# A change to a kernel

A Trainium2 kernel in raw Bass. Each change is traced through the code before it is run; then its result is given, and at the end why.

## The inputs

From the reference program:

~~~python
D_MODEL = 2048
BATCH = 1
SEQ = 256
DEPTH = 1
DEC_BATCH = 8
DEC_SEQ = 8
PAST_LEN = 2048
PAGE_SIZE = 128
HEAD_DIM = 128
N_HEADS = D_MODEL // HEAD_DIM
N_KV_HEADS = 4
GROUP = N_HEADS // N_KV_HEADS
KV_W = N_KV_HEADS * HEAD_DIM
CMP_LEN = 32
CMP_STRIDE = 16
CMP_SUB = CMP_LEN // CMP_STRIDE
CMP_HID = HEAD_DIM
SLC_LEN = 64
SLC_TOP = 16
N_LOCAL_BLOCKS = 2
WINDOW = 512
WIN_BLK = 128
SLC_Q_CHUNK = 64
CONV_DIM = D_MODEL
CONV_W = 3
D_FF = 4 * D_MODEL
N_KV_KINDS = 4
RMS_EPS = 1e-6
NEG = -1e30
SCALE = HEAD_DIM ** -0.5
W_IN_SPLITS = (N_HEADS * HEAD_DIM,) + (KV_W,) * 6 + (3 * N_HEADS,) + (CONV_DIM,) * 3 + (D_MODEL,) * 2
W_IN_COLS = sum(W_IN_SPLITS)
kernel_name = "nsa_shortconv_gated_hybrid_step"
~~~

The reference program's inputs, by name, type and shape:

~~~text
x_prompt: float32 [1, 256, 2048]
x_sample: float32 [8, 8, 2048]
c_prompt: float32 [1, 2048]
c_sample: float32 [8, 2048]
cache_nsa_kv: float32 [1, 160, 128, 4, 4, 128]
page_table: int32 [8, 16]
state_win_kv: float32 [1, 8, 512, 2, 4, 128]
state_conv: float32 [1, 8, 2, 2048]
w_ada: float32 [1, 2048, 12288]
b_ada: float32 [1, 12288]
norm1_g: float32 [1, 2048]
norm2_g: float32 [1, 2048]
w_in: float32 [1, 2048, 15408]
w_cmp_k1: float32 [1, 4096, 128]
w_cmp_k2: float32 [1, 128, 128]
pe_cmp_k: float32 [1, 32, 128]
w_cmp_v1: float32 [1, 4096, 128]
w_cmp_v2: float32 [1, 128, 128]
pe_cmp_v: float32 [1, 32, 128]
conv_w: float32 [1, 3, 2048]
conv_b: float32 [1, 2048]
w_attn_proj: float32 [1, 2048, 2048]
w_conv_proj: float32 [1, 2048, 2048]
w_out: float32 [1, 2048, 2048]
w_mlp1: float32 [1, 2048, 8192]
w_mlp2: float32 [1, 8192, 2048]
normf_g: float32 [2048]
~~~

## The kernel

This version passes the check below. Parts that the changes do not touch are left out, as marked.

~~~python
import concourse.bass as bass
from concourse import mybir
from contextlib import ExitStack
F32 = mybir.dt.float32
F32R = mybir.dt.float32r
I32 = mybir.dt.int32
ALU = mybir.AluOpType
ACT = mybir.ActivationFunctionType
AX = mybir.AxisListType
ds = bass.ds
P = 128
D = 2048
KT = D // P
NPR = 256
NB, NSTEP = 8, 8
NSM = NB * NSTEP
NT = NPR + NSM
NSEQ = 1 + NB
NH, NKV, GRP, HD = 16, 4, 4, 128
KVW = NKV * HD
PAST = 2048
PAGE = 128
NPAGE = PAST // PAGE
WIN = 512
CLEN, CSTR = 32, 16
NC_S = PAST // CSTR - 1
NC_P = NPR // CSTR - 1
SLC = 64
NSB = PAST // SLC + 1
FF = 4 * D
EPS = 1e-6
NEG = -1e30
SCALE = HD ** -0.5
COL_Q, COL_KV, COL_G = 0, D, D + 6 * KVW
COL_U = COL_G + 3 * NH
COL_B, COL_C = COL_U + D, COL_U + 2 * D
COL_MA, COL_MC = COL_U + 3 * D, COL_U + 4 * D
T_CONV, T_MC, T_WC, T_MA, T_Q, T_KV = 0, 48, 64, 80, 96, 112
T_WA, T_WO, T_MLP, T_END = 136, 152, 168, 296
CH = KT // 2
POOL_STEPS = 18
CREDIT = 8
class Steps:
    def __init__(self, eng, sem, first=0):
        self.eng, self.sem, self.base, self.k, self.regs = eng, sem, first, 0, []
    def did(self, ins):
        ins.then_inc(self.sem, 1)
        self.k += 1
        return self
    def value(self):
        v = self.base + self.k
        for reg, per, k in self.regs:
            v = reg * per + v + k
        return v
    def wait(self):
        self.eng.wait_ge(self.sem, self.value())
    def enter(self, reg, per):
        self.regs.append((reg, per, self.k))
        self.k = 0
    def leave(self, times):
        reg, per, before = self.regs.pop()
        assert self.k == per, f"{self.sem}: {self.k} steps in an iteration, {per} stated"
        self.k = before + per * times
def build_step(nc, A):
    ctx = ExitStack()
    with ctx:
        def at(name, shape, offset, dt=F32):
            return nc.alloc_sbuf_tensor_at("sb_" + name, shape, dt, offset=offset)
        def sem(name):
            return ctx.enter_context(nc.semaphore(name))
        def dram(name, shape):
            return nc.dram_tensor("scratch_" + name, shape, F32, kind="Internal").ap()
        TOK = KT * NT * 4
        A_SMALL = 16512
        A_HI = A_SMALL + 11776
        A_LO = A_HI + TOK
        A_Q = A_LO + TOK
        A_KV = A_Q + TOK
        A_GA = A_KV + 24 * NT * 4
        A_MX = A_GA + TOK
        A_RING = A_MX + TOK + 256
        A_END = 229344
        used = [A_SMALL]
        def small(name, shape, dt=F32):
            n = 4
            for s in shape[1:]:
                n *= s
            o = used[0]
            used[0] = o + (n + 31) // 32 * 32
            assert used[0] <= A_HI, (name, used[0], A_HI)
            return at(name, shape, o, dt)
# ... lines 92 to 97 left out
        A_CS = used[0]
# ... lines 99 to 122 left out
        ga = at("ga", [P, KT, NT], A_GA)
        mx = at("mx", [P, KT, NT], A_MX)
        x0 = at("x0", [P, KT, NT], A_RING + 32768)
        x1 = at("x1", [P, KT, NT], A_GA)
# ... lines 127 to 132 left out
        A_CV = A_KV + TOK
# ... lines 134 to 150 left out
        KEYS = 2 * PAST + CSTR
        keyT_hi = at("keyT_hi", [P, 2, KEYS], A_HI + 65536, F32R)
        keyT_lo = at("keyT_lo", [P, 2, KEYS], A_HI + 65536 + 8 * KEYS, F32R)
        pages = at("pages", [P, 2, NPAGE, 2 * HD], A_RING)
        A_T = A_HI + 65536 + 16 * KEYS
# ... lines 156 to 161 left out
        A_P = A_RING
# ... lines 163 to 180 left out
        PT = at("PT_p", [P, 2, 4, P], A_P + 38400)
# ... lines 182 to 186 left out
        A_S = A_HI
# ... lines 188 to 190 left out
        k_new_all = at("k_new_all", [P, 16, NSM], A_RING + 16384)
        S_s = at("S_s", [P, PAST + NSTEP], A_RING + 24576)
        W_s = at("W_s", [P, WIN + NSTEP], A_RING + 24576 + 8224)
        C_s = at("C_s", [P, P], A_RING + 24576 + 8224 + 2080)
# ... lines 195 to 199 left out
        A_M = A_RING + 55328
# ... lines 201 to 224 left out
        bank = [ctx.enter_context(nc.psum_tensor(f"bank{i}", [P, 512], F32)) for i in range(8)]
# ... lines 226 to 235 left out
        vc_d = dram("vc", [NB, NC_S, NKV, P])
        x_d = dram("x", [P, KT, NT])
        g_d = dram("gates", [48, NSTEP, NB])
        s_rows = sem("start_rows_loaded")
        s_xrows = sem("x_rows_loaded")
        s_w1 = sem("compress_weights_loaded")
        s_const = sem("constants_made")
        s_tr = sem("start_transposes_done")
        s_prm = sem("start_rows_turned")
        s_x0 = sem("x_feature_major")
        s_ids = sem("page_ids_loaded")
        s_page = [sem("pair0_pages_loaded"), sem("pair1_pages_loaded")]
        s_w1_hi = sem("compress_weights_hi")
        s_w1_lo = sem("compress_weights_lo")
        s_kt_bank = sem("key_bank_filled")
        s_kt_hi = sem("key_bank_hi_copied")
# ... lines 252 to 287 left out
        s_dv = sem("dve_chain")
        s_xsp = sem("x_spilled")
        s_xadd = sem("x_tile_updated")
        s_xld = sem("x_back")
# ... lines 292 to 339 left out
        def banks_before(n, pc):
            return 2 * pc if isinstance(n, int) and n == 0 else n * 13 + 2 * pc - (3 if pc < 2 else 0)
        def prob_banks_before(b, last):
            return b * 13 + (10 if last else 14)
        def sample_steps(eng, step):
            step(None, 0, 0, True)
            with eng.Fori(0, NB // 2 - 1) as i:
                step(i * 2, i * 2 + 1, 1, True)
                step(i * 2 + 1, i * 2 + 2, 0, True)
            step(NB - 2, NB - 1, 1, False)
            step(NB - 1, None, 0, False)
        @block.sync
        def _(sp):
# ... lines 353 to 375 left out
            def load_pages(b):
                return [sp.value_load(page_ids[0:1, ds(b * NPAGE + pg, 1)], min_val=0, max_val=A["cache_nsa_kv"].shape[1] - 1)
                        for pg in range(NPAGE)]
            def unit_pages(b, u, page):
                kind, pair = u % 4 // 2, u % 2
                sp.wait_ge(s_kt_bank, b * 32 + 8 * u - 8 + 2 * CREDIT)
                for pg in range(NPAGE):
                    sp.dma_start(pages[:, pair, pg, :],
                                 cache[ds(page[pg], 1), :, kind, 256 * pair:256 * pair + 256].rearrange("a p n -> p (a n)")).then_inc(s_page[pair], 16)
            def ada_panel(b, p):
                sp.wait_ge(s_ada_pe, b * 6 + p - 1 + CREDIT)
                sp.dma_start(ada_raw[:, p % 2, :, :], w_ada[:, :, ds(b * 1536 + 256 * p, 256)]).then_inc(s_ada[p % 2], 16)
            def compress_loads(b, last):
                page = load_pages(b)
                for u in range(4):
                    if u == 2 and not last:
                        page = load_pages(b + 1)
                    if u < 2 or not last:
                        unit_pages(b, u + 2, page)
                    for p in ((2 * u + 2, 2 * u + 3) if u < (2 if last else 3) else ()):
                        ada_panel(b, p)
            sp.wait_ge(s_ids, 16)
            first = load_pages(0)
            unit_pages(0, 0, first)
            unit_pages(0, 1, first)
            sp.wait_ge(s_tr, 18)
            ada_panel(0, 0)
            ada_panel(0, 1)
            with sp.Fori(0, NB - 1) as b:
                compress_loads(b, False)
            compress_loads(NB - 1, True)
            sp.wait_ge(s_ada_pe, 6 * NB + CREDIT)
            sp.dma_start(x0[:, :, :], x_d).then_inc(s_xld, 16)
            sp.wait_ge(s_kt_bank, 32 * NB + 2 * CREDIT)
            def panel(t, src):
                slot = (t // 2) % 2 if isinstance(t, int) else t[1] // 2 % 2
                sp.wait_ge(s_lo, (2 * t if isinstance(t, int) else 2 * t[0] + 2 * t[1]) - 4 + CREDIT)
                sp.dma_start(raw[:, slot, :, :], src).then_inc(s_raw[slot], 16)
            def dense(t0, n, src):
                with sp.Fori(0, n // 4) as i:
                    for j in range(2):
                        panel((i * 4 + t0, 2 * j), src(i * 512 + 256 * j))
            with sp.Fori(0, 4) as i:
                for half in range(2):
                    for k, col in enumerate((COL_U, COL_C, COL_B)):
                        panel((i * 12 + T_CONV, 6 * half + 2 * k), w_in[:, :, ds(i * 512 + col + 256 * half, 256)])
# ... lines 422 to 471 left out
                        panel((f * 32 + i * 4 + T_MLP + 16, 2 * j),
                              w_mlp2[ds(f, 1), :, :, ds(i * 512 + 256 * j, 256)].rearrange("a p t n -> p (a t) n"))
            for tt in range(3):
                for done in s_fev:
                    sp.wait_ge(done, 2 * (tt + 1))
                if tt < 2:
                    sp.dma_start(A["out_y_prompt"][0, P * tt:P * tt + P, :], y_rows[:, tt % 2, :]).then_inc(s_out, 16)
                else:
                    sp.dma_start(A["out_y_sample"].rearrange("b s n -> (b s) n"), y_rows[0:NSM, 0, :]).then_inc(s_out, 16)
            sp.wait_ge(s_out, 16 * 3)
            sp.wait_ge(s_rowdma, 16 * NKV * (5 + NB))
            sp.wait_ge(s_win, 16 * (NB + 2))
        @block.gpsimd
        def _(pool):
            chain = Steps(pool, s_pool)
            chain.did(pool.memset(ident[:, :], 0.0))
            pool.memset(ones[:, :], 1.0).then_inc(s_const, 1)
            chain.wait()
            pool.affine_select(out=ident[:, :], in_=ident[:, :], compare_op=ALU.not_equal, fill=1.0, base=0,
                               pattern=[[-1, P]], channel_multiplier=1).then_inc(s_const, 1)
            pool.wait_ge(s_x0, 16)
            pool.dma_start(x_d, mx[:, :, :]).then_inc(s_xsp, 16)
            with pool.Fori(0, NB) as b:
                for kind in range(2):
                    for pair in range(2):
                        pool.wait_ge(s_cmp_ev, b * 4 + 2 * kind + pair + 1 + CREDIT)
                        pool.sem_inc(s_pass[2], 1)
                        if kind == 0:
                            pool.dma_start(kc_d[ds(b, 1), :, 2 * pair:2 * pair + 2, :].rearrange("a p h c -> p (a h) c"),
                                           kc_out[:, :, :]).then_inc(s_cmp_st[0], 16)
                        else:
                            pool.dma_start(vc_d[ds(b, 1), :, 2 * pair:2 * pair + 2, :].rearrange("a p h c -> p (a h) c"),
                                           vc_out[:, :, :]).then_inc(s_cmp_st[1], 16)
                        pool.wait_ge(s_cmp_st[kind], b * 32 + 16 * pair + 16)
                        pool.sem_inc(s_cmp_free[kind], 1)
            for b in range(NB):
                pool.dma_start(A["out_win_sample"][0, b, 0:WIN - NSTEP].rearrange("t k h d -> t (k h d)"),
                               A["state_win_kv"][0, b, NSTEP:WIN].rearrange("t k h d -> t (k h d)")).then_inc(s_win, 16)
            pool.wait_ge(s_gate, 5)
            pool.dma_start(g_d, gTs[:, :, :]).then_inc(s_gdma, 16)
            pool.wait_ge(s_gdma, 16)
            pool.dma_start(gate_s[:, :, :], g_d.rearrange("(r h) s b -> (h s) r b", r=3)).then_inc(s_gdma, 16)
# ... lines 514 to 545 left out
            def compressed(b, par):
                pool.dma_start(kc_s[:, par], kc_d[ds(b, 1)].rearrange("a p h c -> p (a h) c")).then_inc(s_cd[par], 16)
                pool.dma_start(vc_s[:, par], vc_d[ds(b, 1)].rearrange("a p h c -> p (a h) c")).then_inc(s_cd[par], 16)
# ... lines 549 to 568 left out
            pool.wait_ge(s_m, 16)
            pool.dma_start(x1[:, :, :], x_d).then_inc(s_xld1, 16)
            pool.wait_ge(s_fin, 4)
            pool.dma_start(A["out_conv_prompt"][0, 0].rearrange("j (t p) -> j t p", p=P), cs_rows[0:2]).then_inc(s_win, 16)
            pool.dma_start(A["out_conv_sample"][0].rearrange("b j (t p) -> (b j) t p", p=P), cs_rows[2:18]).then_inc(s_win, 16)
        @block.scalar
        def _(act):
# ... lines 576 to 578 left out
            act.sem_inc(s_sqt, CREDIT)
            act.sem_inc(s_rowfree, CREDIT)
            act.sem_inc(s_rev, CREDIT)
            act.sem_inc(s_ptev, CREDIT)
            act.sem_inc(s_ktev[0], CREDIT)
            act.wait_ge(s_w1, 64)
            for kind in range(2):
                act.activation(w1_hi[:, kind], w1[:, kind], ACT.Copy).then_inc(s_w1_hi, 1)
            for k in range(KT):
                act.wait_ge(s_tr, 3 + k)
                act.activation(mx[:, k, :], bank[2 + k % 4][:, 0:NT], ACT.Copy).then_inc(s_x0, 1)
                if k >= 4:
                    act.wait_ge(s_sqp0, k - 3)
                act.activation(sq_start[:, k % 4, :], bank[2 + k % 4][:, 0:NT], ACT.Square).then_inc(s_sq, 1)
            act.wait_ge(s_nsum, 2)
            act.activation(rbc[:, :], rbc[:, :], ACT.Sqrt).then_inc(s_nsum, 1)
            act.wait_ge(s_prm, 11)
            act.activation(cs[:, :, 0:NSEQ], cT[:, :, :], ACT.Silu).then_inc(s_silu, 1)
            act.wait_ge(s_w1_lo, 2)
            act.wait_ge(s_pe_b, 4)
            act.wait_ge(s_xsp, 16)
            act.activation(keyT_hi[:, :, 2 * PAST:KEYS], ident[:, 0:2 * CSTR].rearrange("p (a c) -> p a c", a=2), ACT.Copy).then_inc(s_w1_hi, 1)
            def keys_hi(b, u, f):
                act.wait_ge(s_kt_bank, b * 32 + 8 * u + f + 1 + 2 * CREDIT)
                act.wait_ge(s_cmp_h, b * 4 + u - 1 + CREDIT)
                act.activation(keyT_hi[:, u % 2, 512 * f:512 * f + 512], bank[f % 4][:, :], ACT.Copy).then_inc(s_kt_hi, 1)
            def compress_act(b, last):
                for u in range(4):
                    kind, pair = u // 2, u % 2
                    def ada_row_out(p):
                        act.wait_ge(s_ada_pe, b * 6 + p + 1 + CREDIT)
                        act.activation(ada_row[:, :], bank[7][:, 0:256], ACT.Copy).then_inc(s_ada_row, 1)
                    for f in range(8):
                        if f in (0, 4) and u < 3:
                            ada_row_out(2 * u + f // 4)
                        if f == 5:
                            act.wait_ge(s_cmp_h, b * 4 + u + 1 + CREDIT)
                            act.wait_ge(s_cmp_o, b * 4 + u + CREDIT)
                            act.activation(gelu[:, :].rearrange("p (h c) -> p h c", h=2),
                                           bank[4 + pair][:, 0:2 * P].rearrange("p (h c) -> p h c", h=2)[:, :, 0:NC_S], ACT.Gelu_apprx_tanh,
                                           bias=pe_col[:, kind:kind + 1]).then_inc(s_gelu, 1)
                        if not (last and u == 3):
                            keys_hi(b, u + 1, f)
            for f in range(8):
                keys_hi(0, 0, f)
            with act.Fori(0, NB - 1) as b:
                compress_act(b, False)
            compress_act(NB - 1, True)
            def root(n):
                act.wait_ge(s_nsum, 3 * n + 2)
                act.activation(rbc[:, :], rbc[:, :], ACT.Sqrt).then_inc(s_nsum, 1)
            def modulate_act(shift, n):
                for g in range(4):
                    act.wait_ge(s_zt, 4 * n + g + 1)
                    for k in range(4 * g, 4 * g + 4):
                        act.activation(act_hi[:, k, 0:NPR], sq[:, k, 0:NPR], ACT.Identity, bias=shift[:, k, 0:1])
                    act.activation(act_hi[:, 4 * g:4 * g + 4, NPR:NT], sq[:, 4 * g:4 * g + 4, NPR:NT], ACT.Copy).then_inc(s_z, 1)
            act.wait_ge(s_cmp_h, 4 * NB + CREDIT)
            modulate_act(ada[:, 0:KT, :], 0)
            def hi(i, per, t, ch):
                act.wait_ge(s_raw[(t // 2) % 2], i * (4 * per) + 16 * (t // 4 + 1))
                act.wait_ge(s_chunk, i * (2 * per) + 2 * t + ch - 3 + CREDIT)
                act.activation(w_hi[:, (2 * t + ch) % 4], raw[:, (t // 2) % 2, CH * ch:CH * ch + CH, P * (t % 2):P * (t % 2) + P],
                               ACT.Copy).then_inc(s_hi, 1)
            def dense_act(t0, n, evac, per=4, last=False, outer=None):
                def body(i, stop):
                    for j in range(per):
                        t = t0 + j
                        ahead = not (stop and j >= per - 2)
                        step = i if outer is None else outer * 8 + i
                        if ahead:
                            hi(step, 4 if outer is not None else per, t + 2, 0)
                        evac(i, j)
                        if ahead:
                            hi(step, 4 if outer is not None else per, t + 2, 1)
# ... lines 654 to 658 left out
            def tile_done(i, t, per=4):
                act.wait_ge(s_chunk, i * (2 * per) + 2 * t + 2 + CREDIT)
            for c in range(4):
                hi(0, 4, c // 2, c % 2)
            def ev_conv(i, j):
                if j % 6 >= 4:
                    m = 2 * (j // 6) + j % 2
                    act.wait_ge(s_ev, i * 12 + T_CONV + j + 1 + CREDIT)
                    fence()
                    act.activation(z_hi[:, ds(i * 4 + m, 1), :], z_sb[:, j % 2, :].unsqueeze(1), ACT.Copy).then_inc(s_z, 1)
# ... lines 669 to 671 left out
            def ev_to(dst, t0, func):
                def ev(i, j):
                    tile_done(i, t0 + j)
                    fence()
                    act.activation(dst[:, ds(i * 4 + j, 1), :], bank[j % 4][:, 0:NT].unsqueeze(1), func).then_inc(s_ev, 1)
                return ev
            act.wait_ge(s_zl, 16)
            dense_act(T_MC, 16, ev_to(mx, T_MC, ACT.Sigmoid))
            dense_act(T_WC, 16, lambda i, j: None)
            dense_act(T_MA, 16, ev_to(ga, T_MA, ACT.Sigmoid))
# ... lines 682 to 732 left out
                def keys_copy(pc):
                    for hd in range(0, NKV, 2):
                        act.wait_ge(s_ktr, n * 20 + 4 * pc + hd + 1 + 2 * CREDIT)
                        act.wait_ge(s_ssc, n * 6 + (pc if pc >= 2 else 0) + CREDIT)
                        act.activation(kT[:, pc % 2, hd, :], bank[0][:, :], ACT.Copy).then_inc(s_ktev[0], 1)
                def exps(br):
                    act.wait_ge(s_sm, b * 5 + 1 + br)
                    w, st = (S_s, W_s)[br], st2[1 - par]
                    act.activation(w[:, :], w[:, :], ACT.Exp, scale=SCALE, bias=st[:, 4 + br:5 + br],
                                   accum_out=st[:, 7 + br:8 + br]).then_inc(s_sexp, 1)
# ... lines 743 to 767 left out
            def split_act(src, wait_for):
                wait_for()
                for g in range(4):
                    act.activation(act_hi[:, 4 * g:4 * g + 4, :], src[:, 4 * g:4 * g + 4, :], ACT.Copy).then_inc(s_z, 1)
# ... lines 772 to 774 left out
            dense_act(T_WA, 16, lambda i, j: None)
            split_act(mx, lambda: act.wait_ge(s_m, 16))
            def ev_squares(norm, done):
                def ev(i, j):
                    act.wait_ge(s_xadd, i * 4 + j + 1 + done)
                    act.wait_ge(s_sqp, i * 4 + j - 2 + 17 * norm + CREDIT)
                    fence()
                    act.activation(sqt[:, j, :].unsqueeze(1), x1[:, ds(i * 4 + j, 1), :], ACT.Square).then_inc(s_sqt, 1)
                return ev
# ... lines 784 to 786 left out
            def mlp(f, last):
                def ev_hidden(i, j):
                    n = f * 32 + i * 4
                    act.wait_ge(s_chunk, n * 2 + 2 * (T_MLP + j) + 2 + CREDIT)
                    act.wait_ge(s_hid, f * 16 + i * 4 + j - 3 + CREDIT)
                    act.activation(rl[:, j, :], bank[j][:, 0:NT], ACT.Relu).then_inc(s_ev, 1)
                    act.wait_ge(s_ev, n + T_MLP + j + 1 + CREDIT)
                    fence()
                    act.activation(hid_hi[:, ds(i * 4 + j, 1), :], rl[:, j, :].unsqueeze(1), ACT.Square).then_inc(s_hidh, 1)
                dense_act(T_MLP, 16, ev_hidden, outer=f)
                dense_act(T_MLP + 16, 16, ev_squares(1, 64) if last else lambda i, j: None, outer=f, last=last)
# ... lines 798 to 815 left out
        def _(pe):
# ... lines 817 to 831 left out
            tr(bank[0][:, 288:320], rows[0:32, 6, :], ident[0:32, 0:32])
            tr(bank[0][:, 320:352], rows[0:32, 7, :], ident[0:32, 0:32]).then_inc(s_tr, 1)
            for k in range(3):
                last = tr(bank[1][:, P * k:P * k + P], rows[:, 3 + k, :], ident[:, :])
            last.then_inc(s_tr, 1)
            pe.wait_ge(s_w1, 64)
            pe.wait_ge(s_prm, 11)
# ... lines 839 to 845 left out
            def start_squares(k):
                pe.wait_ge(s_sq, k + 1)
                mm(bank[7][:, 0:NT], ones[:, :], sq_start[:, k % 4, :], start=(k == 0), stop=(k == KT - 1)).then_inc(s_sqp0, 1)
            for k in range(KT):
                if k >= 4:
                    pe.wait_ge(s_sq, k - 3)
                for tt in range(3):
                    n = P if tt < 2 else NSM
                    last = tr(bank[2 + k % 4][:, P * tt:P * tt + n], x_rows[0:n, tt, P * k:P * k + P], ident[0:n, 0:n])
                last.then_inc(s_tr, 1)
                if k == 2:
                    pe.wait_ge(s_pe_b, 2)
                    for kind in range(2):
                        last = mm(bank[6][:, 256 + kind:257 + kind], pe_rows[:, P * kind:P * kind + P], sel9[:, 0:1], start=True, stop=True)
                    last.then_inc(s_pe_b, 1)
                if k >= 2:
                    start_squares(k - 2)
            start_squares(KT - 2)
            start_squares(KT - 1)
            pe.wait_ge(s_sqp0, KT)
            pe.sem_inc(s_nsum, 1)
            pe.wait_ge(s_nsum, 2)
            pe.wait_ge(s_x0, 16)
            pe.wait_ge(s_silu, 1)
            pe.wait_ge(s_pe_b, 4)
            pe.wait_ge(s_w1_lo, 3)
            def keys_bank(b, u, f):
                kind, pair = u // 2, u % 2
                if f == 0:
                    pe.wait_ge(s_page[pair], b * (32 * NPAGE) + 16 * NPAGE * (kind + 1))
                pe.wait_ge(s_kt_ev, b * 32 + 8 * u + f - 3 + CREDIT)
                for pg in range(4):
                    last = tr(bank[f % 4][:, P * pg:P * pg + P], pages[:, pair, 4 * (f % 4) + pg, P * (f // 4):P * (f // 4) + P], ident[:, :])
                last.then_inc(s_kt_bank, 1)
            def compress_pe(b, last_one):
                def ada_prod(p):
                    pe.wait_ge(s_ada[p % 2], b * 48 + 16 * (p // 2) + 16)
                    pe.wait_ge(s_ada_ev, b * 6 + p + CREDIT)
                    for kk in range(4):
                        for g in range(4):
                            last = mm(bank[7][32 * g:32 * g + 32, 0:256], cs[:, 4 * kk + g, :], ada_raw[:, p % 2, 4 * kk + g, :],
                                      start=(kk == 0), stop=(kk == 3))
                    last.then_inc(s_ada_pe, 1)
                def ada_turn(p):
                    pe.wait_ge(s_ada_row, b * 6 + p + 1)
                    for half in range(2):
                        last = mm(bank[7][:, 16 * half:16 * half + NSEQ], ada_row[:, P * half:P * half + P], sel9[:, :], start=True, stop=True)
                    last.then_inc(s_ada_t, 1)
                for u in range(4):
                    kind, pair = u // 2, u % 2
                    if u < 3:
                        ada_prod(2 * u)
                    pe.wait_ge(s_kt_ev, b * 32 + 8 * u + 8 + CREDIT)
                    pe.wait_ge(s_gelu, b * 4 + u - 1 + CREDIT)
                    hout = bank[4 + pair][:, 0:2 * P]
                    for f in range(8):
                        for r in range(6 * f, min(6 * f + 6, CLEN)):
                            k_hi, k_lo = (k[:, pair, r:r + CSTR * (2 * P - 1) + 1:CSTR] for k in (keyT_hi, keyT_lo))
                            mm(hout, w1_hi[:, kind, r, :], k_hi, start=(r == 0), stop=False)
                            mm(hout, w1_lo[:, kind, r, :], k_hi, start=False, stop=False)
                            last = mm(hout, w1_hi[:, kind, r, :], k_lo, start=False, stop=(r == CLEN - 1))
                            if r == CLEN - 1:
                                last.then_inc(s_cmp_h, 1)
                        if not (last_one and u == 3):
                            keys_bank(b, u + 1, f)
                        if u < 3:
                            if f in (1, 5):
                                ada_turn(2 * u + f // 4)
                            elif f == 3:
                                ada_prod(2 * u + 1)
                    pe.wait_ge(s_gelu, b * 4 + u + 1 + CREDIT)
                    pe.wait_ge(s_cmp_ev, b * 4 + u + CREDIT)
                    if kind == 0:
                        last = mm(bank[6][:, 0:2 * NC_S], w2[:, 0, :], gelu[:, :], start=True, stop=True)
                    else:
                        for hh in range(2):
                            last = mm(bank[6][0:NC_S, P * hh:P * hh + P], gelu[:, NC_S * hh:NC_S * hh + NC_S], w2[:, 1, :],
                                      start=True, stop=True)
                    last.then_inc(s_cmp_o, 1)
            for f in range(8):
                keys_bank(0, 0, f)
            with pe.Fori(0, NB - 1) as b:
                compress_pe(b, False)
            compress_pe(NB - 1, True)
            def dense_pe(t0, n, x_hi, x_lo, per=4, outer=None, first=None, groups=0, after=lambda i, j: None):
                times = n // per
                if first is not None:
                    first()
                with pe.Fori(0, times) as i:
                    for j in range(per):
                        t = t0 + j
                        step = i * per if outer is None else outer * 32 + i * 4
                        pe.wait_ge(s_ev, step + t + 1 - 4 + CREDIT)
                        for ch in range(2):
                            pe.wait_ge(s_lo, step * 2 + 2 * t + ch + 1 + CREDIT)
                            if j == 0 and groups:
                                pe.wait_ge(s_h, groups - 2 + 2 * ch)
                            buf = (2 * t + ch) % 4
                            for k in range(CH):
                                kk = CH * ch + k
                                out = bank[t % 4][:, 0:NT]
                                mm(out, w_hi[:, buf, k, :], x_hi[:, kk, :], start=(kk == 0), stop=False)
# ... lines 948 to 985 left out
                def rows_turn(n):
                    tt, kg = n // 2, n % 2
                    if n >= 2:
                        pe.wait_ge(s_rev, h * 6 + n - 1 + CREDIT)
                    else:
                        pe.wait_ge(s_ptev, h * 10 + CREDIT)
                    pe.sem_inc(s_pass[1], 1)
                    rows_n = P if tt < 2 else NSM
                    k0, kn = (0, 4) if kg == 0 else (4, 2)
                    for k in range(kn):
                        last = tr(bank[n % 2][0:rows_n, P * k:P * k + P], kv_b[:, k0 + k, P * tt:P * tt + rows_n], ident[:, :])
                    last.then_inc(s_rtr, 1)
# ... lines 998 to 1020 left out
                def turn(u):
                    pe.wait_ge(s_exp, h * 24 + 2 * u + 10)
                    if u >= 2:
                        pe.wait_ge(s_ptev, h * 10 + u + 1 + CREDIT)
                    for k in ((0, 2) if u % 2 == 0 else (0, 1, 2, 3)):
                        last = tr(bank[u % 2][:, P * k:P * k + P], S_p[:, u, k // 2, P * (k % 2):P * (k % 2) + P], ident[:, :])
                    last.then_inc(s_pt, 1)
# ... lines 1028 to 1048 left out
            def sample_pe(b, n, par, more):
                def keys(pc):
                    slot = pc % 2 if pc < 4 else 2
                    if pc < 4:
                        pe.wait_ge(s_kd[slot], n * 128 + 64 * (pc // 2 + 1))
                    else:
                        pe.wait_ge(s_kd[2], n * 16 + 16)
                    for h in range(NKV):
                        pe.wait_ge(s_ktev[h % 2], banks_before(n, pc) + h // 2 + CREDIT)
                        for k in range(4):
                            last = tr(bank[h % 2][:, P * k:P * k + P], krow[:, slot, k, P * h:P * h + P], ident[:, :])
                        last.then_inc(s_ktr, 1)
                def scores(pc):
                    for eng in range(2):
                        pe.wait_ge(s_ktev[eng], banks_before(n, pc) + 2 + CREDIT)
                    pe.wait_ge(s_sev, n * 5 + (pc - 1 if pc >= 2 else 0) + CREDIT)
                    for h in range(NKV):
                        last = mm(bank[2 + pc % 2][32 * h:32 * h + 32, :], q_s[par][:, 32 * h:32 * h + 32], kT[:, pc % 2, h, :],
                                  start=True, stop=True)
                    last.then_inc(s_ssc, 1)
# ... lines 1069 to 1090 left out
                if b is not None:
                    for f in range(6):
# ... lines 1093 to 1097 left out
                        if f == 5:
                            tr(bank[1][0:NSTEP, 0:P], S_s[:, PAST:PAST + NSTEP], ident[:, :])
                            last = tr(bank[1][0:NSTEP, P:2 * P], W_s[:, WIN:WIN + NSTEP], ident[:, :])
                        last.then_inc(s_ptr, 1)
# ... lines 1102 to 1108 left out
                    def weigh(br, probs, values, start, stop):
                        for h in range(NKV):
                            last = mm(bank[5][32 * h:32 * h + 32, P * br:P * br + P], probs[:, 32 * h:32 * h + 32], values[:, P * h:P * h + P],
                                      start=start, stop=stop)
                        return last
# ... lines 1114 to 1138 left out
            def square_sums(norm):
                pe.wait_ge(s_zero, norm + 1)
                mm(bank[7][:, 0:NT], ones[:, :], sqt[:, 3, :], start=True, stop=False)
                def after(i, j):
                    pe.wait_ge(s_sqt, i * 4 + j + 16 * norm + CREDIT)
                    mm(bank[7][:, 0:NT], ones[:, :], sqt[:, (j - 1) % 4, :], start=False, stop=False).then_inc(s_sqp, 1)
                return after
            def square_sums_end(norm):
                pe.wait_ge(s_sqt, 16 * norm + 16 + CREDIT)
                mm(bank[7][:, 0:NT], ones[:, :], sqt[:, 3, :], start=False, stop=True).then_inc(s_sqp, 1)
                pe.wait_ge(s_sqp, 17 * norm + 17 + CREDIT)
                pe.sem_inc(s_nsum, 1)
# ... lines 1151 to 1153 left out
            def outer_first(taken, hidden=None):
                pe.wait_ge(s_ev, taken)
                if hidden is not None:
                    pe.wait_ge(s_hid, hidden)
                pe.sem_inc(s_pass[1], 1)
            def mlp(f, last):
                dense_pe(T_MLP, 16, act_hi, act_lo, outer=f, first=lambda: outer_first(f * 32 + T_MLP + CREDIT), groups=16)
                after = square_sums(1) if last else lambda i, j: None
                dense_pe(T_MLP + 16, 16, hid_hi, hid_lo, outer=f, after=after,
                         first=lambda: outer_first(f * 32 + T_MLP + 16 + CREDIT, f * 16 + 16 + CREDIT))
# ... lines 1164 to 1183 left out
        def _(dve):
# ... lines 1185 to 1187 left out
            V = nc.vector
            def seq(ins):
                step.did(ins)
                step.wait()
            dve.wait_ge(s_tr, 2)
            V.tensor_copy(params[:, :], bank[0][:, 0:112]).then_inc(s_prm, 1)
            V.tensor_copy(b_ada[:, :], bank[0][:, 128:224]).then_inc(s_prm, 1)
# ... lines 1195 to 1197 left out
            V.memset(peT[:, 64:96], 0.0).then_inc(s_prm, 1)
            V.tensor_copy(cT[:, :, 1:NSEQ], bank[1][:, 0:P].rearrange("p (b t) -> p t b", b=NB)).then_inc(s_prm, 1)
            for k in range(2):
                V.tensor_copy(prevT[:, 8 * k:8 * k + 8, :],
                              bank[1][:, P + P * k:2 * P + P * k].rearrange("p (r t) -> p r t", r=8)).then_inc(s_prm, 1)
            V.memset(cs[:, :, :], 0.0).then_inc(s_prm, 1)
            V.tensor_reduce(sel9[:, :], ident[:, :].rearrange("p (g s) -> p s g", g=4)[:, 0:NSEQ, :], AX.X, ALU.add).then_inc(s_prm, 1)
            def rstd(n):
                dve.wait_ge(s_nsum, 3 * n + 1)
                V.tensor_scalar(rbc[:, :], bank[7][:, 0:NT], 1.0 / D, EPS, ALU.mult, ALU.add).then_inc(s_nsum, 1)
                dve.wait_ge(s_nsum, 3 * n + 3)
                seq(V.reciprocal(rbc[:, :], rbc[:, :]))
            dve.wait_ge(s_pe_b, 1)
            V.tensor_copy(pe_rows[:, :], bank[6][:, 0:256]).then_inc(s_pe_b, 1)
            for kind in range(2):
                dve.wait_ge(s_w1_hi, kind + 1)
                V.tensor_tensor(w1_lo[:, kind], w1[:, kind], w1_hi[:, kind].bitcast(F32), ALU.subtract).then_inc(s_w1_lo, 1)
            dve.wait_ge(s_pe_b, 3)
            V.tensor_copy(pe_col[:, :], bank[6][:, 256:258]).then_inc(s_pe_b, 1)
            rstd(0)
            dve.wait_ge(s_w1_hi, 3)
            V.tensor_tensor(keyT_lo[:, :, 2 * PAST:KEYS], keyT_hi[:, :, 2 * PAST:KEYS].bitcast(F32), keyT_hi[:, :, 2 * PAST:KEYS].bitcast(F32),
                            ALU.subtract).then_inc(s_w1_lo, 1)
            def keys_lo(b, u, f):
                dve.wait_ge(s_kt_hi, b * 32 + 8 * u + f + 1)
                part = (slice(None), u % 2, slice(512 * f, 512 * f + 512))
                V.tensor_tensor(keyT_lo[part], bank[f % 4][:, :], keyT_hi[part].bitcast(F32), ALU.subtract).then_inc(s_kt_ev, 1)
            def compress_dve(b, last):
                for u in range(4):
                    kind, pair = u // 2, u % 2
                    def ada_out(p):
                        dve.wait_ge(s_ada_t, b * 6 + p + 1)
                        V.tensor_tensor(ada[:, ds(b * 12 + 2 * p, 2), :],
                                        bank[7][:, 0:32].rearrange("p (a c) -> p a c", a=2)[:, :, 0:NSEQ],
                                        b_ada[:, ds(b * 12 + 2 * p, 2)].unsqueeze(2).to_broadcast([P, 2, NSEQ]), ALU.add).then_inc(s_ada_ev, 1)
                    for f in range(8):
                        if not (last and u == 3):
                            keys_lo(b, u + 1, f)
                        if f in (2, 5) and u < 3:
                            ada_out(2 * u + f // 4)
                    dve.wait_ge(s_cmp_free[kind], b * 2 + pair + CREDIT)
                    dve.wait_ge(s_cmp_o, b * 4 + u + 1 + CREDIT)
                    if kind == 0:
                        V.tensor_copy(kc_out[:, :, :], bank[6][:, 0:2 * NC_S].rearrange("p (h c) -> p h c", h=2)).then_inc(s_cmp_ev, 1)
                    else:
                        V.tensor_copy(vc_out[:, :, :], bank[6][0:NC_S, 0:2 * P].rearrange("p (h d) -> p h d", h=2)).then_inc(s_cmp_ev, 1)
            for f in range(8):
                keys_lo(0, 0, f)
            with dve.Fori(0, NB - 1) as b:
                compress_dve(b, False)
            compress_dve(NB - 1, True)
            dve.wait_ge(s_ada_ev, 48 + CREDIT)
            dve.wait_ge(s_cmp_o, 4 * NB + CREDIT)
            sh1, sc1v, gt1, sh2, sc2v, gt2 = (ada[:, 16 * k:16 * k + 16, :] for k in range(6))
            def per_seq(v, k0, kn):
                return v[:, k0:k0 + kn, 1:NSEQ].unsqueeze(3).to_broadcast([P, kn, NB, NSTEP])
            def by_seq(x):
                return x.rearrange("p k (b s) -> p k b s", b=NB)
            def lo(i, per, t, ch):
                dve.wait_ge(s_hi, i * (2 * per) + 2 * t + ch + 1)
                buf = (2 * t + ch) % 4
                V.tensor_tensor(w_lo[:, buf], raw[:, (t // 2) % 2, CH * ch:CH * ch + CH, P * (t % 2):P * (t % 2) + P],
                                w_hi[:, buf].bitcast(F32), ALU.subtract).then_inc(s_lo, 1)
            def modulate(x, gain, shift, scale, n, z0, ready=None):
                seq(V.scalar_tensor_tensor(out=a_mul[:, :, :], in0=scale, scalar=1.0,
                                           in1=gain.unsqueeze(2).to_broadcast([P, KT, NSEQ]), op0=ALU.add, op1=ALU.mult))
                if ready is not None:
                    ready()
                def scaled(g):
                    k4 = slice(4 * g, 4 * g + 4)
                    h_s = sq[:, k4, NPR:NT]
                    seq(V.tensor_tensor(h_s, x[:, k4, NPR:NT], rbc[:, NPR:NT].unsqueeze(1).to_broadcast([P, 4, NSM]), ALU.mult))
                    seq(V.tensor_tensor(by_seq(h_s), by_seq(h_s), per_seq(a_mul, 4 * g, 4), ALU.mult))
                    V.tensor_tensor(by_seq(h_s), by_seq(h_s), per_seq(shift, 4 * g, 4), ALU.add)
                    for k in range(4 * g, 4 * g + 4):
                        last = V.scalar_tensor_tensor(out=sq[:, k, 0:NPR], in0=x[:, k, 0:NPR], scalar=a_mul[:, k, 0:1],
                                                      in1=rbc[:, 0:NPR], op0=ALU.mult, op1=ALU.mult)
                    last.then_inc(s_zt, 1)
                def low(g):
                    dve.wait_ge(s_z, z0 + g + 1)
                    for k in range(4 * g, 4 * g + 4):
                        V.scalar_tensor_tensor(out=act_lo[:, k, 0:NPR], in0=sq[:, k, 0:NPR], scalar=shift[:, k, 0:1],
                                               in1=act_hi[:, k, 0:NPR].bitcast(F32), op0=ALU.add, op1=ALU.subtract)
                    k4 = slice(4 * g, 4 * g + 4)
                    V.tensor_tensor(act_lo[:, k4, NPR:NT], sq[:, k4, NPR:NT], act_hi[:, k4, NPR:NT].bitcast(F32), ALU.subtract).then_inc(s_h, 1)
                scaled(0)
                scaled(1)
# ... lines 1285 to 1293 left out
                def body(i, stop):
                    for j in range(per):
                        t = t0 + j
                        ahead = not (stop and j >= per - 2)
                        base = i if outer is None else outer * 8 + i
                        if ahead:
                            lo(base, 4 if outer is not None else per, t + 2, 0)
                        evac(i, j)
                        if ahead:
                            lo(base, 4 if outer is not None else per, t + 2, 1)
# ... lines 1304 to 1311 left out
            def tile_done(i, t, per=4):
                dve.wait_ge(s_chunk, i * (2 * per) + 2 * t + 2 + CREDIT)
# ... lines 1314 to 1316 left out
            def ev_conv(i, j):
# ... lines 1318 to 1334 left out
                else:
# ... lines 1336 to 1346 left out
                    dve.wait_ge(s_z, i * 4 + 4 + 2 * (j // 6) + m + 1)
                    V.tensor_tensor(z_lo[:, ds(kt, 1), :], z_sb[:, m, :].unsqueeze(1), z_hi[:, ds(kt, 1), :].bitcast(F32), ALU.subtract).then_inc(s_zl, 1)
            dense_dve(T_CONV, 48, ev_conv, per=12, chain=40)
            dense_dve(T_MC, 16, lambda i, j: None)
            def ev_wc(i, j):
                tile_done(i, T_WC + j)
                kt = ds(i * 4 + j, 1)
                V.tensor_tensor(mx[:, kt, :], mx[:, kt, :], bank[j][:, 0:NT].unsqueeze(1), ALU.mult).then_inc(s_ev, 1)
            dve.wait_ge(s_ev, T_WC + CREDIT)
            dense_dve(T_WC, 16, ev_wc)
            dense_dve(T_MA, 16, lambda i, j: None)
            dve.wait_ge(s_gate, 1)
            V.tensor_tensor(gw_lo[:, :, :], gw[:, :, :], gw_hi[:, :, :].bitcast(F32), ALU.subtract).then_inc(s_gate, 1)
            dve.wait_ge(s_gate, 4)
            V.tensor_copy(gTs[:, :, :], gT[:, NPR:NT].rearrange("p (b s) -> p s b", b=NB)).then_inc(s_gate, 1)
# ... lines 1362 to 1371 left out
            def bundle(h):
                V.tensor_scalar(q_b[:, :, :], qo[:, ds(h * GRP, GRP), 0:NPR], 1.0, None, ALU.mult).then_inc(s_bun, 1)
                V.tensor_scalar(kc_b[:, :], kc_p[:, ds(h, 1), :].rearrange("p a c -> p (a c)"), 1.0, None, ALU.mult).then_inc(s_bun, 1)
                V.tensor_scalar(kv_b[:, :, :], kv[:, :, :].rearrange("p (k h) t -> p k h t", h=NKV)[:, :, ds(h, 1), :].rearrange("p k a t -> p k (a t)"),
                                1.0, None, ALU.mult).then_inc(s_bun, 1)
# ... lines 1377 to 1414 left out
                def store(w):
                    dve.wait_ge(s_otr, h * 8 + w + 1)
                    V.tensor_scalar(qo[:, ds(h * GRP + w // 2, 1), P * (w % 2):P * (w % 2) + P],
                                    bank[7 - w % 2][:, 0:P].unsqueeze(1), 1.0, None, ALU.mult).then_inc(s_oev, 1)
# ... lines 1419 to 1459 left out
            def new_rows(n, par):
                V.tensor_scalar(q_s[par][:, :].rearrange("p (h s) -> p h s", h=NH), qo[:, :, ds(n * NSTEP + NPR, NSTEP)], 1.0, None, ALU.mult).then_inc(s_new, 1)
                V.tensor_scalar(knew[par][:, :, :], k_new_all[:, :, ds(n * NSTEP, NSTEP)], 1.0, None, ALU.mult).then_inc(s_new, 1)
            new_rows(0, 0)
            def sample_dve(b, n, par, more):
                bst, nst = st2[1 - par], st2[par]
                def keys_out(pc):
                    for hd in range(1, NKV, 2):
                        dve.wait_ge(s_ktr, n * 20 + 4 * pc + hd + 1 + 2 * CREDIT)
                        dve.wait_ge(s_ssc, n * 6 + (pc if pc >= 2 else 0) + CREDIT)
                        V.tensor_copy(kT[:, pc % 2, hd, :], bank[1][:, :]).then_inc(s_ktev[1], 1)
                def scores_out(pc):
                    dve.wait_ge(s_ssc, n * 6 + 1 + pc + 1 + CREDIT)
                    if pc < 4:
                        V.tensor_tensor(S_s[:, 512 * pc:512 * pc + 512].rearrange("p (n k) -> p n k", k=SLC),
                                        bank[2 + pc % 2][:, :].rearrange("p (n k) -> p n k", k=SLC),
                                        selb[:, 8 * pc:8 * pc + 8].unsqueeze(2).to_broadcast([P, 8, SLC]), ALU.add).then_inc(s_sev, 1)
                    else:
                        V.tensor_tensor(W_s[:, 0:WIN], bank[2][:, :], mask_w[:, 0:WIN], ALU.add).then_inc(s_sev, 1)
                def bias(br):
                    w = (S_s, W_s)[br]
                    seq(V.tensor_reduce(bst[:, 1 + br:2 + br], w[:, :], AX.X, ALU.max))
                    V.tensor_scalar(bst[:, 4 + br:5 + br], bst[:, 1 + br:2 + br], -SCALE, None, ALU.mult).then_inc(s_sm, 1)
# ... lines 1483 to 1510 left out
                if n is not None:
                    seq(V.tensor_tensor(S_s[:, PAST:PAST + NSTEP], bank[4][:, P:P + NSTEP], mask_n[:, :], ALU.add))
                    seq(V.tensor_tensor(W_s[:, WIN:WIN + NSTEP], bank[4][:, P + NSTEP:P + 2 * NSTEP], mask_n[:, :], ALU.add))
                    dve.wait_ge(s_selp, n * 3 + 3)
# ... lines 1515 to 1555 left out
            def sample_dve_steps():
                sample_dve(None, 0, 0, True)
                with dve.Fori(0, NB // 2 - 1) as i:
                    step.enter(i, 12)
                    sample_dve(i * 2, i * 2 + 1, 1, True)
                    sample_dve(i * 2 + 1, i * 2 + 2, 0, True)
                    step.leave(NB // 2 - 1)
                sample_dve(NB - 2, NB - 1, 1, False)
                sample_dve(NB - 1, None, 0, False)
            sample_dve_steps()
            def split_dve(src, z0):
                for g in range(4):
                    dve.wait_ge(s_z, z0 + g + 1)
                    k4 = slice(4 * g, 4 * g + 4)
                    V.tensor_tensor(act_lo[:, k4, :], src[:, k4, :], act_hi[:, k4, :].bitcast(F32), ALU.subtract).then_inc(s_h, 1)
            split_dve(qo, 20)
            for c in range(4):
                lo(0, 4, T_WA + c // 2, c % 2)
            def ev_wa(i, j):
                kt = ds(i * 4 + j, 1)
                tile_done(i, T_WA + j)
                V.tensor_tensor(ga[:, kt, :], ga[:, kt, :], bank[j][:, 0:NT].unsqueeze(1), ALU.mult).then_inc(s_ev, 1)
                dve.wait_ge(s_ev, i * 4 + T_WA + j + 1 + CREDIT)
                V.tensor_tensor(mx[:, kt, :], mx[:, kt, :], ga[:, kt, :], ALU.add).then_inc(s_m, 1)
            dense_dve(T_WA, 16, ev_wa)
            dve.wait_ge(s_m, 16)
            split_dve(mx, 24)
            dve.wait_ge(s_xld1, 16)
            def ev_add(gate, t0, outer=None):
# ... lines 1585 to 1602 left out
            def mlp(f, last):
                def ev_hidden(i, j):
                    n = f * 16 + i * 4 + j + 1
                    dve.wait_ge(s_hidh, n)
                    seq(V.tensor_tensor(rl2[:, j, :], rl[:, j, :], rl[:, j, :], ALU.mult))
                    V.tensor_tensor(hid_lo[:, ds(i * 4 + j, 1), :], rl2[:, j, :].unsqueeze(1), hid_hi[:, ds(i * 4 + j, 1), :].bitcast(F32),
                                    ALU.subtract).then_inc(s_hid, 1)
                dense_dve(T_MLP, 16, ev_hidden, outer=f, chain=4)
                if last:
                    V.memset(sqt[:, 3, :], 0.0).then_inc(s_zero, 1)
                dense_dve(T_MLP + 16, 16, ev_add(gt2, T_MLP + 16, outer=f), outer=f, last=last, chain=4)
# ... lines 1614 to 1631 left out
_INS = ["x_prompt", "x_sample", "c_prompt", "c_sample", "cache_nsa_kv", "page_table", "state_win_kv", "state_conv",
        "w_ada", "b_ada", "norm1_g", "norm2_g", "w_in", "w_cmp_k1", "w_cmp_k2", "pe_cmp_k", "w_cmp_v1", "w_cmp_v2", "pe_cmp_v",
        "conv_w", "conv_b", "w_attn_proj", "w_conv_proj", "w_out", "w_mlp1", "w_mlp2", "normf_g"]
_OUTS = [("y_prompt", (1, 256, 2048)), ("y_sample", (8, 8, 2048)), ("kv_prompt", (1, 1, 256, 4, 4, 128)),
         ("kv_sample", (1, 8, 8, 4, 4, 128)), ("win_prompt", (1, 1, 256, 2, 4, 128)), ("win_sample", (1, 8, 512, 2, 4, 128)),
         ("conv_prompt", (1, 1, 2, 2048)), ("conv_sample", (1, 8, 2, 2048))]
def kernel(**inputs):
# ... lines 1639 to 1644 left out
    for name in _INS:
        a = _np.ascontiguousarray(inputs[name])
        arrays[f"in_{name}"] = a
        A[name] = nc.dram_tensor(f"in_{name}", a.shape, _mybir.dt.from_np(a.dtype), kind="ExternalInput").ap()
    for name, shape in _OUTS:
        A[f"out_{name}"] = nc.dram_tensor(f"res_{name}", shape, _mybir.dt.float32, kind="ExternalOutput").ap()
# ... lines 1651 to 1654 left out
~~~

## The check

Each version is built for the chip and then run in the instruction-level simulator with its race detector on. The run must end, and the outputs must be finite and agree with the reference within bounds. A version can fail by a data race, a semaphore race, a deadlock, NaN or inf, wrong values, a read of memory that it has not written, or a refusal by the build. The simulator fills memory that was never written with NaN and refuses most reads of bytes that still belong to an earlier tile. The race detector takes semaphore waits and drains, with what follows from them, as order. Queue order serves between TensorE's matmuls and transposes, except in the row-tile case below; on another engine it does not order a compute instruction's write after an earlier compute instruction's read, whatever the distance. It also counts as data races, when nothing orders them, two engines on one PSUM bank and 32-partition quadrant, reads included; two matmuls from different row tiles of one tiling mode into one bank and quadrant; and two Pool instructions in which different Q7 cores both read or both write the same 16 partitions, the cores being counted from each operand's start partition. A wait on an engine's compute instruction covers its earlier compute instructions. Most reads of SBUF or PSUM bytes last written under another tensor's name are refused, padding included.

## Change 1, to the kernel above

~~~diff
--- before.py
+++ after.py
@@ -398,7 +398,8 @@
             first = load_pages(0)
             unit_pages(0, 0, first)
             unit_pages(0, 1, first)
-            sp.wait_ge(s_tr, 18)
+            sp.wait_ge(s_x0, 16)
+            sp.dma_start(x_d, mx[:, :, :]).then_inc(s_xsp, 16)
             ada_panel(0, 0)
             ada_panel(0, 1)
             with sp.Fori(0, NB - 1) as b:
@@ -489,8 +490,6 @@
             chain.wait()
             pool.affine_select(out=ident[:, :], in_=ident[:, :], compare_op=ALU.not_equal, fill=1.0, base=0,
                                pattern=[[-1, P]], channel_multiplier=1).then_inc(s_const, 1)
-            pool.wait_ge(s_x0, 16)
-            pool.dma_start(x_d, mx[:, :, :]).then_inc(s_xsp, 16)
             with pool.Fori(0, NB) as b:
                 for kind in range(2):
                     for pair in range(2):
@@ -596,7 +595,6 @@
             act.activation(cs[:, :, 0:NSEQ], cT[:, :, :], ACT.Silu).then_inc(s_silu, 1)
             act.wait_ge(s_w1_lo, 2)
             act.wait_ge(s_pe_b, 4)
-            act.wait_ge(s_xsp, 16)
             act.activation(keyT_hi[:, :, 2 * PAST:KEYS], ident[:, 0:2 * CSTR].rearrange("p (a c) -> p a c", a=2), ACT.Copy).then_inc(s_w1_hi, 1)
             def keys_hi(b, u, f):
                 act.wait_ge(s_kt_bank, b * 32 + 8 * u + f + 1 + 2 * CREDIT)
@@ -621,6 +619,7 @@
                             keys_hi(b, u + 1, f)
             for f in range(8):
                 keys_hi(0, 0, f)
+            act.wait_ge(s_xsp, 16)
             with act.Fori(0, NB - 1) as b:
                 compress_act(b, False)
             compress_act(NB - 1, True)
@@ -868,7 +867,6 @@
             pe.wait_ge(s_x0, 16)
             pe.wait_ge(s_silu, 1)
             pe.wait_ge(s_pe_b, 4)
-            pe.wait_ge(s_w1_lo, 3)
             def keys_bank(b, u, f):
                 kind, pair = u // 2, u % 2
                 if f == 0:
@@ -924,6 +922,7 @@
                     last.then_inc(s_cmp_o, 1)
             for f in range(8):
                 keys_bank(0, 0, f)
+            pe.wait_ge(s_w1_lo, 3)
             with pe.Fori(0, NB - 1) as b:
                 compress_pe(b, False)
             compress_pe(NB - 1, True)
@@ -1215,9 +1214,6 @@
             dve.wait_ge(s_pe_b, 3)
             V.tensor_copy(pe_col[:, :], bank[6][:, 256:258]).then_inc(s_pe_b, 1)
             rstd(0)
-            dve.wait_ge(s_w1_hi, 3)
-            V.tensor_tensor(keyT_lo[:, :, 2 * PAST:KEYS], keyT_hi[:, :, 2 * PAST:KEYS].bitcast(F32), keyT_hi[:, :, 2 * PAST:KEYS].bitcast(F32),
-                            ALU.subtract).then_inc(s_w1_lo, 1)
             def keys_lo(b, u, f):
                 dve.wait_ge(s_kt_hi, b * 32 + 8 * u + f + 1)
                 part = (slice(None), u % 2, slice(512 * f, 512 * f + 512))
@@ -1242,7 +1238,12 @@
                     else:
                         V.tensor_copy(vc_out[:, :, :], bank[6][0:NC_S, 0:2 * P].rearrange("p (h d) -> p h d", h=2)).then_inc(s_cmp_ev, 1)
             for f in range(8):
+                if f == 6:
+                    dve.wait_ge(s_xsp, 16)
                 keys_lo(0, 0, f)
+            dve.wait_ge(s_w1_hi, 3)
+            V.tensor_tensor(keyT_lo[:, :, 2 * PAST:KEYS], keyT_hi[:, :, 2 * PAST:KEYS].bitcast(F32), keyT_hi[:, :, 2 * PAST:KEYS].bitcast(F32),
+                            ALU.subtract).then_inc(s_w1_lo, 1)
             with dve.Fori(0, NB - 1) as b:
                 compress_dve(b, False)
             compress_dve(NB - 1, True)
~~~

### Trace

1. The hunks, in order:
 - SP: the wait `s_tr` 18 becomes `s_x0` 16, and the spill `x_d <- mx`, counting on `s_xsp`, is now issued here.
 - Pool: the same wait and spill are removed.
 - ACT: `s_xsp` 16 moves from before the `keyT_hi` tail copy to after the eight `keys_hi(0,0,f)`.
 - PE: `s_w1_lo` 3 moves from before `keys_bank` to after the eight first banks.
 - DVE: the tail subtract of `keyT_lo` moves to after `keys_lo(0,0,7)`, and a wait `s_xsp` 16 is added at f = 6.

2. Addresses. TOK = 16·320·4 = 20480. A_HI = 28288, A_LO = 48768, A_Q = 69248, A_KV = 89728, A_GA = 120448, A_MX = 140928, A_RING = 161664. So `mx` covers 140928..161408. KEYS = 4112. `keyT_hi` starts at 93824 and ends at 126720. `keyT_lo` covers 126720..159616, and A_T = 159616. Thus `mx` meets `keyT_lo` and the first 1792 bytes at A_T, but never `keyT_hi`.

3. SP. Does `s_x0` 16 still give what `s_tr` 18 gave? ACT adds the 16th `s_x0` after `act.wait_ge(s_tr, 3 + k)` with k = 15, which is 18. The order carries over and also covers every ACT write of `mx`. The spill is a plain SBUF-to-DRAM copy, which SP may issue. It increments by 16, and the Trainium skill says a full 16 means all data has landed. `ada_panel(0,0)` could already run beside the spill before, since it waited only for `s_tr` 18; that overlap is unchanged in kind.

4. Can SP's longer wait close a cycle? ACT's copies need `s_w1`, `s_tr` and, from k = 5, `s_sqp0`. PE's transposes need `s_sq`, `s_prm`, `s_w1` and `s_pe_b`. None needs an ada panel or the spill, and both first page units are issued before the wait. No cycle here.

5. ACT before its moved wait. The tail copy writes 110208..110272 and 126656..126720, and `keys_hi(0,0,f)` writes 93824..110208; all lie below `mx`. Other earlier users of those bytes were never ordered by the spill's read of `mx`; `s_w1_lo` 2, `s_pe_b` 4 and `s_nsum` 2 remain. The tail reads `ident`, made on Pool. ACT has waited for `s_tr`, whose transposes read `ident`; PE's wait for `s_const` is in unprinted lines, and the change leaves it alone. `ada_row` and `gelu`, whose places are left out, are first written in `compress_act`, after the moved wait.

6. DVE, f by f for pair 0. f writes 126720 + 2048f onward. f = 0 covers 126720..128768, f = 5 ends at 139008, and f = 6 covers 139008..141056. Only f = 6 passes 140928, by 128 bytes. `if f == 6: dve.wait_ge(s_xsp, 16)` stands before it. f = 7 covers 141056..143104. The tails are 143104..143168 and 159552..159616, both inside `mx` and now after the wait. `kc_out` and `vc_out` come later still.

7. The order formerly supplied by `s_w1_hi` 3 before `keys_lo`: `keys_lo` waits for `s_kt_hi`, which ACT adds after its tail copy. The tail subtract keeps its own `s_w1_hi` 3. For `sq_start`, possibly aliased, DVE follows `s_kt_hi`, hence `s_kt_bank`, hence PE after `s_sqp0` 16.

8. PE's earlier banks. `keys_bank(0,0,f)` fills banks 0..3. Banks 2..5 held x transposes: `s_x0` 16 closes the copies, and `start_squares(15)` waited for `s_sq` 16 after the squares. Banks 0 and 1 were read by DVE before `s_prm` 11. Bank 7's `rstd` read is closed by `s_nsum` 2, bank 6 by `s_pe_b` 4. `pages` still needs `s_page`.

9. Loop of waits: PE f = 4 needs `s_kt_ev` 1+CREDIT from DVE f = 0, which needs `s_kt_hi` 1 and so bank f = 0. PE f = 7 needs four past the credit, from DVE f = 3, before the spill wait. The wait added at DVE f = 6 needs only SP's spill. After f = 7 DVE adds `s_w1_lo` 3; PE needs nothing from itself beyond its eighth bank. It proceeds. The first matmuls, with r ≥ 16 reaching key 4111, read the tail after that wait.

10. `x_d` readers. SP loads `x0` after `s_ada_pe` 6·NB+CREDIT, and PE reached those products after `s_w1_lo` 3, which follows DVE's `s_xsp` wait. Pool's `x1` load follows `s_m` 16, much later. Pool's `kc_out` store waits for `s_cmp_ev`. The printed `s_xsp` waits have a single increment behind them.

11. Weighing: no fault was found. The riskiest new access is the DVE write `keys_lo(0,0,6)` into the last 128 bytes of its span, inside `mx`; the f == 6 wait closes it. Remaining doubt lies in unprinted buffer places near A_T. The forecast is a pass.

Verdict before the run: it passes the check (chance of passing: 90 in 100).

### Result

The version passed the check.

## Why change 1 passed

A near version deadlocked:

~~~text
DeadlockException: Deadlock detected!
simulate(): machine quiescent with 11 timeline(s) still parked — deadlock:
  Core 0: PE waits for DVE, DVE waits for ACT, ACT waits for PE.
  The program has branches, so an instruction said to be still to come may never run.
  Core 0: PE is stuck at I-6605 (EventSemaphore, just before kernel.py:877): compress_weights_lo (Sem111) is 2 and must be >= 3. DVE I-13495 (TensorTensor, kernel.py:1245) would add 1, but comes 9 instructions after I-13478, where DVE is stuck.
[cut]
~~~

From that version to this one:

~~~diff
--- before.py
+++ after.py
@@ -868,5 +868,4 @@
             pe.wait_ge(s_silu, 1)
             pe.wait_ge(s_pe_b, 4)
-            pe.wait_ge(s_w1_lo, 3)
             def keys_bank(b, u, f):
                 kind, pair = u // 2, u % 2
@@ -924,4 +923,5 @@
             for f in range(8):
                 keys_bank(0, 0, f)
+            pe.wait_ge(s_w1_lo, 3)
             with pe.Fori(0, NB - 1) as b:
                 compress_pe(b, False)
~~~

Change 1 moves the tail subtract of `keyT_lo`, which adds the third `s_w1_lo`, behind all eight `keys_lo(0, 0, f)` on DVE. Those need `s_kt_hi` from ACT, and ACT's `keys_hi` needs `s_kt_bank` from PE's `keys_bank`. PE must therefore fill its first eight banks before it waits for that third count. The line that keeps this right is `pe.wait_ge(s_w1_lo, 3)` standing after the loop of `keys_bank(0, 0, f)`.

The near version kept that wait before the loop. Its message shows PE stuck with compress_weights_lo at 2 and 3 required; the DVE TensorTensor I-13495 that would add 1 comes after I-13478, where DVE is stuck, and DVE waits for ACT, ACT for PE. The rule comes from the code and the message: a wait must not precede the work that leads to its own increment.

The other risk is overwriting `mx` while SP's spill reads it. `keyT_lo` starts at 126720 and `mx` at 140928, so f = 0 to 5 end at 139008, and only f = 6 (139008 to 141056) first reaches it. `if f == 6: dve.wait_ge(s_xsp, 16)` closes that; the Trainium skill's DMA page says that the full 16 means all the data has landed. No run of a version without that line is shown.

On a chip. No chip run of this version is shown, and a pass in the simulator leaves that open.

The trace in hindsight. The forecast was right. Step 9 decided it: it followed PE to its eighth bank without `s_w1_lo` 3 and DVE to the third count after f = 7, which is the cycle that the near version closes. Step 6 settled the overwrite: 126720 + 6·2048 = 139008, plus 2048 is 141056, which is 128 bytes past 140928. The places of `ada_row`, `gelu` and `sq_start` (steps 5 and 7) and PE's wait for `s_const` (step 5) rest on left-out lines; the pass shows no fault there in the simulator.

To carry over. When a change moves an increment behind a pipeline of several engines, check that every wait for it also moves behind the work that feeds that pipeline; and when a spill now overlaps such writes, compute the first trip whose bytes reach the spilled buffer and check that the wait stands before it.
